# A change to a kernel

A Trainium2 kernel in Tile. Each change is traced through the code before it is run; then its result is given, and at the end why.

## The inputs

From the reference program:

~~~python
D_MODEL = 2048
BATCH = 1
SEQ = 512
DEPTH = 1
GRID_W = 64
CTX_LEN = 256
CHUNK = 128
ROWS_PER_CHUNK = CHUNK // GRID_W
MIX_W = D_MODEL
A_WIDTH = MIX_W // 2
A_HEADS = 8
A_HEAD_DIM = A_WIDTH // A_HEADS
B_WIDTH = MIX_W - A_WIDTH
B_HEADS = 4
B_DV = B_WIDTH // B_HEADS
B_DK = B_DV // 2
B_KEY_W = B_HEADS * B_DK
GATE_RANK = 16
GATE_TAU = 16.0
FFN_HIDDEN = -(-8 * D_MODEL // (3 * 256)) * 256
P_IN = 2 * A_WIDTH + 2 * B_KEY_W + 2 * B_WIDTH + 2 * GATE_RANK
EPS = 1e-6
kernel_name = 'hybrid_gmlp_gla_prefix_dit'
_drawn_inputs = setup_inputs
def setup_inputs(seed: int = 0) -> dict:
    key = jax.random.key(seed)
    ks = iter(jax.random.split(key, 32))
    f32 = jnp.float32
    def nrm(shape, scale=1.0):
        return jax.random.normal(next(ks), shape, f32) * scale
    def gain(shape):
        return 1.0 + nrm(shape, 0.05)
    L = DEPTH
    return {
        'x': nrm((BATCH, SEQ, D_MODEL)),
        'c': nrm((BATCH, D_MODEL)),
        'ctx': nrm((BATCH, CTX_LEN, D_MODEL)),
        'c_ctx': nrm((D_MODEL,)),
        'w_mod': nrm((L, D_MODEL, 6 * D_MODEL), 0.5 * D_MODEL ** -0.5),
        'b_mod': nrm((L, 6 * D_MODEL), 0.01),
        'g_pre_mix': gain((L, D_MODEL)),
        'g_post_mix': gain((L, D_MODEL)),
        'g_pre_ffn': gain((L, D_MODEL)),
        'g_post_ffn': gain((L, D_MODEL)),
        'w_in': nrm((L, D_MODEL, P_IN), D_MODEL ** -0.5),
        'gmlp_ln_g': gain((L, A_WIDTH)),
        'gmlp_ln_b': nrm((L, A_WIDTH), 0.01),
        'gmlp_ws': nrm((L, A_HEADS, CHUNK, CHUNK), CHUNK ** -0.5),
        'gmlp_bs': gain((L, A_HEADS, CHUNK)),
        'gla_wd2_fwd': nrm((L, GATE_RANK, B_KEY_W), GATE_RANK ** -0.5),
        'gla_bd_fwd': nrm((L, B_KEY_W), 0.1),
        'gla_wd2_bwd': nrm((L, GATE_RANK, B_KEY_W), GATE_RANK ** -0.5),
        'gla_bd_bwd': nrm((L, B_KEY_W), 0.1),
        'gla_out_g': gain((L, B_WIDTH)),
        'w_out': nrm((L, MIX_W, D_MODEL), MIX_W ** -0.5),
        'w_ffn_in': nrm((L, D_MODEL, 2 * FFN_HIDDEN), D_MODEL ** -0.5),
        'w_ffn_out': nrm((L, FFN_HIDDEN, D_MODEL), FFN_HIDDEN ** -0.5),
    }
def setup_inputs(seed=0):
    import zlib
    import numpy as np
    out = dict(_drawn_inputs(seed))
    spreads = {}
    factors = {'ctx': 2.773,
     'c_ctx': 4.233,
     'b_mod': 3.519,
     'g_post_mix': 3.499,
     'g_pre_ffn': 2.853,
     'g_post_ffn': 3.79,
     'gmlp_ln_g': 6.208,
     'gmlp_ln_b': 64.0,
     'gmlp_bs': 6.447,
     'gla_wd2_fwd': 3.473,
     'gla_bd_fwd': 8.0,
     'gla_wd2_bwd': 2.837,
     'gla_bd_bwd': 8.0,
     'gla_out_g': 6.951}
    for name, (base, spread) in spreads.items():
        noise = np.random.default_rng([zlib.crc32(name.encode()), seed]).standard_normal(out[name].shape)
        drawn = base * np.exp(spread * noise) if base else spread * noise
        out[name] = __import__('jax').numpy.asarray(drawn.astype(out[name].dtype))
    for name, factor in factors.items():
        out[name] = (out[name] * factor).astype(out[name].dtype)
    return out
~~~

## The kernel

This version passes the check below. Parts that the changes do not touch are left out, as marked.

~~~python
from contextlib import ExitStack
import numpy as np
import concourse.bass as bass
import concourse.tile as tile
from concourse import mybir
from concourse._compat import with_exitstack
F32 = mybir.dt.float32
F32R = mybir.dt.float32r
BF16 = mybir.dt.bfloat16
U8 = mybir.dt.uint8
I32 = mybir.dt.int32
AF = mybir.ActivationFunctionType
ALU = mybir.AluOpType
AX = mybir.AxisListType
P = 128
D = 2048
KT = D // P
SEQ = 512
NT = SEQ // P
CTX = 256
NC = CTX // P
HID = 5632
HB = 4
EPS = 1e-6
QSCALE = 128.0 ** -0.5
OU, OV, OQ, OK, OVV, OG, OD = 0, 1024, 2048, 2560, 3072, 4096, 5120
LEVELS = (64, 32, 16, 8, 4, 2, 1)
NS = 44
NF = 33
def host_constants():
    j = np.arange(P)[:, None]
    i = np.arange(P)[None, :]
    eye = (j == i).astype(np.float32)
    mats = np.concatenate(
        [eye, (j <= i) / 16.0, (j >= i) / 16.0, np.ones((P, P))],
        axis=1,
    ).astype(np.float32)
    masks = [((j // (2 * s) == i // (2 * s)) & (j // s != i // s)) for s in LEVELS]
    return np.ascontiguousarray(mats), np.ascontiguousarray(np.concatenate(masks, axis=1).astype(np.float32))
class Pump:
    def __init__(self):
        self.q = []
        self.rate = 1.0
        self.credit = 0.0
    def step(self):
        self.credit += self.rate
        n = int(self.credit)
        self.credit -= n
        self.run(n)
    def add(self, gen):
        self.q.append(gen)
    def run(self, n):
        while n > 0 and self.q:
            try:
                next(self.q[0])
                n -= 1
            except StopIteration:
                self.q.pop(0)
    def drain(self):
        while self.q:
            self.run(1000)
@with_exitstack
def trunk_kernel(ctx, tc, cmat, cmask, x, c, ctxt, c_ctx, w_mod, b_mod, g_pre_mix, g_post_mix, g_pre_ffn,
                 g_post_ffn, w_in, ln_g, ln_b, w_s, b_s, wd2_f, bd_f, wd2_b, bd_b, out_g, w_out, w_ffn_in,
                 w_ffn_out, out):
    nc = tc.nc
    V, S, T, G = nc.vector, nc.scalar, nc.tensor, nc.gpsimd
    bg, bgm = Pump(), Pump()
    cp = ctx.enter_context(tc.tile_pool(name="cp", bufs=1))
    stg = ctx.enter_context(tc.tile_pool(name="stg", bufs=1))
    s2 = ctx.enter_context(tc.tile_pool(name="s2", bufs=1))
    pm = ctx.enter_context(tc.tile_pool(name="pm", bufs=1, space=bass.MemoryType.PSUM))
    dr = ctx.enter_context(tc.tile_pool(name="dr", bufs=1, space=bass.MemoryType.DRAM))
    def bank(name, main=True):
        return pm.tile([P, 512], F32, tag="mm" if main else "ms", bufs=6 if main else 2, name=name)
    def slot(name, dt=F32, shape=(P, 512)):
        return s2.tile(list(shape), dt, tag="s2", bufs=NS, name=name)
    def mm(o, l, r, start, stop):
        T.matmul(o, lhsT=l, rhs=r, start=start, stop=stop)
    mats = cp.tile([P, 4 * P], F32, name="mats")
    nc.scalar.dma_start(mats, cmat)
    ident, tri_f, tri_b, ones = (mats[:, i * P:(i + 1) * P] for i in range(4))
    def columns(vs, name, queue):
        vin = slot(name)
        r0 = 0
        for v, n in vs:
            queue.dma_start(vin[r0:r0 + n, :P], v.rearrange("(n p) -> n p", p=P))
            r0 += n
        ps = bank(name + "p", False)
        T.transpose(ps[:, :r0], vin[:r0, :P], ident[:r0, :r0])
        return ps[:, :r0]
    cpair = cp.tile([P, 2 * KT], F32, name="cpair")
    S.activation(cpair, columns(((c[0], 16), (c_ctx, 16)), "cin", nc.sync), AF.Silu)
    vec = cp.tile([P, 48], F32, name="vec")
    cx, cc = cpair[:, :KT], cpair[:, KT:]
    gpm, gpf, outg, lng = (vec[:, a:b] for a, b in ((0, 16), (16, 32), (32, 40), (40, 48)))
    def rstd(ss, n, scale, name, eng=None):
        v = cp.tile([P, n], F32, tag=f"rv{n}", bufs=2, name=name + "v")
        r = cp.tile([P, n], F32, tag=f"rr{n}", bufs=4 if n == 1 else 2, name=name + "r")
        t = cp.tile([P, n], F32, tag=f"rt{n}", bufs=2, name=name + "t")
# ... lines 101 to 103 left out
        for _ in range(3):
            if eng is None:
                newton(v, r, t)
            else:
                eng.tensor_tensor(out=t, in0=r, in1=r, op=ALU.mult)
                eng.tensor_tensor(out=t, in0=t, in1=v, op=ALU.mult)
                eng.tensor_scalar(out=t, in0=t, scalar1=-0.5, scalar2=1.5, op0=ALU.mult, op1=ALU.add)
                eng.tensor_tensor(out=r, in0=t, in1=r, op=ALU.mult)
        return r
    def rstd_sum(ss, name, eng=None):
        s1 = cp.tile([P, 1], F32, tag="s1", bufs=4, name=name + "s")
        V.tensor_reduce(out=s1, in_=ss, axis=AX.X, op=ALU.add)
        return rstd(s1, 1, 1.0 / D, name, eng)
    junk = cp.tile([P, 512], BF16, name="junk")
    def newton(v, r, t):
        V.tensor_tensor(out=t, in0=r, in1=r, op=ALU.mult)
        V.scalar_tensor_tensor(out=t, in0=t, scalar=-0.5, in1=v, op0=ALU.mult, op1=ALU.mult)
        V.scalar_tensor_tensor(out=r, in0=t, scalar=1.5, in1=r, op0=ALU.add, op1=ALU.mult)
    def raw_tile(name):
        return stg.tile([P, 1024], F32, tag="raw", bufs=3, name=name)
    latest = [None]
    def load(dst, src):
        latest[0] = nc.sync.dma_start(dst, src).ins
    def load_behind(dst, src):
        if latest[0] is None:
            nc.sync.dma_start(dst, src)
            return
        with tc.issue_after(latest[0]):
            nc.sync.dma_start(dst, src)
    def mod_pool(pool, nraw, nacc, fetch):
        return (lambda n: pool.tile([P, 1024], F32, tag="rawm", bufs=nraw, name=n),
                lambda n: pool.tile([P, 1024], F32, tag="macc", bufs=nacc, name=n), fetch)
    mod_bg = mod_pool(stg, 3, 1, load_behind)
    def mod_acc(c0, n, parts, cvec, name, tiles, pin=False):
        w = parts * n
        c1, co = c0 // D, c0 % D
        def section(m):
            return m[:, c1 * D:(c1 + parts) * D].rearrange("r (i c) -> r i c", i=parts)[:, :, co:co + n]
        acc = tiles[1](name + "acc")[:, :w]
        G.memset(acc, 0.0)
        nc.scalar.dma_start(acc[0:1, :].rearrange("r (i c) -> r i c", i=parts), section(b_mod[0:1]))
        per = 1024 // w
        for k0 in range(0, KT, per):
            raw = tiles[0](f"{name}w{k0}").rearrange("p (k i c) -> p k i c", k=per, i=parts)
            for j in range(per):
                tiles[2](raw[:, j], section(w_mod[0, (k0 + j) * P:(k0 + j + 1) * P]))
            for j in range(per):
                ins = V.scalar_tensor_tensor(out=acc, in0=raw[:, j].rearrange("p i c -> p (i c)"),
                                             scalar=cvec[:, k0 + j:k0 + j + 1], in1=acc, op0=ALU.mult, op1=ALU.add)
                if pin and k0 + j == 0:
                    tc.keep_in_program_order(ins)
            yield None
        yield acc
    def mod_ab(base, k0, nk, cvec, gv, A, B, name, tiles, pin=False):
        n = f"{name}{k0}"
        for acc in mod_acc(base + k0 * P, nk * P, 2, cvec, n, tiles, pin):
            if acc is None:
                yield
        ps = bank(n + "ps", False)
        for j in range(2 * nk):
            mm(ps[:, j:j + 1], acc[:, j * P:(j + 1) * P], ones[:, 0:1], True, True)
        V.tensor_copy(B[:, k0:k0 + nk], ps[:, 0:nk])
        V.scalar_tensor_tensor(out=A[:, k0:k0 + nk], in0=ps[:, nk:2 * nk], scalar=1.0, in1=gv[:, k0:k0 + nk],
                               op0=ALU.add, op1=ALU.mult)
        yield
    def mod_row(base, cb, grow, dst, name):
        n = f"{name}{cb}"
        for acc in mod_acc(base + cb * 1024, 1024, 1, cx, n, mod_bg):
            if acc is None:
                yield
        for j in range(2):
            b = cb * 2 + j
            gb = slot(n + f"g{j}")
            nc.scalar.dma_start(gb, grow[0:1, b * 512:(b + 1) * 512].to_broadcast([P, 512]))
            ps = bank(n + f"ps{j}", False)
            mm(ps, ones, acc[:, j * 512:(j + 1) * 512], True, True)
            V.tensor_tensor(out=dst[b], in0=ps, in1=gb, op=ALU.mult)
            yield
    def split(src, n, name):
        wh = stg.tile([P, 512], F32R, tag="wh", bufs=4, name=name + "h")
        wl = stg.tile([P, 512], F32R, tag="wl", bufs=4, name=name + "l")
        S.copy(wh[:, :n], src)
        V.tensor_tensor(out=wl[:, :n], in0=src, in1=wh[:, :n].bitcast(F32), op=ALU.subtract)
        return wh, wl
    def pump():
        bg.step()
        bgm.step()
    def stream(w, c0, ncol, nk, name, k_first=0):
        per = 1024 // ncol if ncol in (512, 1024) else 2
        for k0 in range(0, nk, per):
            kk = min(per, nk - k0)
            raw = raw_tile(f"{name}r{k0}")[:, :per * ncol].rearrange("p (k c) -> p k c", k=per)
            r = (k_first + k0) * P
            load(raw[:, :kk, :], w[r:r + kk * P, c0:c0 + ncol].rearrange("(k p) c -> p k c", p=P))
            for j in range(kk):
                yield k0 + j, [split(raw[:, j, o:min(o + 512, ncol)], min(512, ncol - o), f"{name}{k0 + j}_{o}")
                               for o in range(0, ncol, 512)]
                pump()
    def three(o, a, b, start, stop, lhs_first=True):
        mm(o, a[0], b[0], start, False)
        mm(o, a[0], b[1], False, False)
        mm(o, a[1], b[0], False, stop)
    def cut(pair, lo, n):
        return pair[0][:, lo:lo + n], pair[1][:, lo:lo + n]
    xt = [[slot(f"x{t}_{b}") for b in range(4)] for t in range(NT)]
    def load_rows(dst, src, t):
        for b in range(4):
            load(dst[b], src[0, t * P:(t + 1) * P, b * 512:(b + 1) * 512])
    def squares(tok, ss, j):
        for b in range(4):
            if j is None or b % 2 == 0:
                S.activation(junk, tok[b], AF.Square, accum_out=ss[:, b:b + 1])
            else:
                V.scalar_tensor_tensor(out=j, in0=tok[b], scalar=1.0, in1=tok[b], op0=ALU.mult, op1=ALU.mult,
                                       accum_out=ss[:, b:b + 1])
    def normalise(tok, name, first=0):
        rs = []
        diag = slot(name + "d").rearrange("p (t i) -> p t i", i=P) if first else None
        for t in range(len(tok)):
            ss = cp.tile([P, 4], F32, tag="ss", bufs=4, name=f"{name}ss{t}")
            squares(tok[t], ss, None)
            rs.append(rstd_sum(ss, f"{name}{t}"))
            if first:
                V.tensor_scalar(out=diag[:, t, :], in0=ident, scalar1=rs[t], scalar2=None, op0=ALU.mult)
        def scale():
            for b in range(first, 4):
                for t in range(len(tok)):
                    tc.keep_in_program_order(S.mul(tok[t][b], tok[t][b], rs[t]))
        return diag, scale
    def turn(o, tok, k, diag=None):
        for i in range(len(tok)):
            src = tok[i][k // 4][:, (k % 4) * P:(k % 4 + 1) * P]
            if diag is None:
                T.transpose(o[:, i * P:(i + 1) * P], src, ident)
            else:
                mm(o[:, i * P:(i + 1) * P], src, diag[:, i, :], True, True)
    modA = cp.tile([P, KT], F32, name="modA")
    modB = cp.tile([P, KT], F32, name="modB")
    cmodA = cp.tile([P, KT], F32, name="cmodA")
    cmodB = cp.tile([P, KT], F32, name="cmodB")
    fmodA = cp.tile([P, KT], F32, name="fmodA")
    fmodB = cp.tile([P, KT], F32, name="fmodB")
    pp_ctx = ExitStack()
    pp = pp_ctx.enter_context(tc.tile_pool(name="pp", bufs=1))
    kq = [pp.tile([P, 2, 512], F32, name=f"kq{h}") for h in range(HB)]
    dT = pp.tile([65, 512], F32, name="dT")
    G.memset(dT[64:65, :], 1.0)
    dcT = pp.tile([65, CTX], F32, name="dcT")
    G.memset(dcT[64:65, :], 1.0)
    def gate_weights(name):
        raw = raw_tile(name + "r")[:, :512]
        load_behind(raw.rearrange("p (k c) -> p k c", c=32), w_in[0, :, OD:OD + 32].rearrange("(k p) c -> p k c", p=P))
        parts = []
        for i in range(2):
            p = slot(f"{name}{i}", F32R).rearrange("p (k c) -> p k c", c=64)
            src = raw[:, i * 256:(i + 1) * 256].rearrange("p (k c) -> p k c", c=32)
            S.copy(p[:, :, 0:32], src)
            V.tensor_tensor(out=p[:, :, 32:64], in0=src, in1=p[:, :, 0:32].bitcast(F32), op=ALU.subtract)
            parts += [p[:, k, :] for k in range(8)]
        return parts
    def low_rank(o, w, h, start, stop):
        mm(o, w, h[0], start, False)
        mm(o, w, h[1], False, stop)
    hx = []
    def modulated(k):
        ps = bank(f"xT{k}", False)
        turn(ps, xt, k, xdiag if k < 4 else None)
        f = slot(f"hf{k}")
        S.activation(f, ps, AF.Identity, bias=modB[:, k:k + 1], scale=modA[:, k:k + 1])
        hi, lo = slot(f"hxh{k}", F32R), slot(f"hxl{k}", F32R)
        S.copy(hi, f)
        V.tensor_tensor(out=lo, in0=f, in1=hi.bitcast(F32), op=ALU.subtract)
        hx.append((hi, lo))
    def modulate_until(k):
        while len(hx) < min(k, ready[0]):
            modulated(len(hx))
    u_dr = dr.tile([8, P, 512], F32, name="u_dr")
    a_dr = dr.tile([8, P, 512], F32, name="a_dr")
    x1_dr = dr.tile([NT, P, D], F32, name="x1_dr")
    sp_ctx = ExitStack()
    sp = sp_ctx.enter_context(tc.tile_pool(name="sp", bufs=1))
    mod_first = mod_pool(sp, 10, 2, load_behind)
    C0 = OQ + 384
    def land(ps, dst, first, scale=1.0, rows=P):
        if first:
            S.mul(dst, ps[:rows, :], scale)
        else:
            V.scalar_tensor_tensor(out=dst, in0=ps[:rows, :], scalar=scale, in1=dst, op0=ALU.mult, op1=ALU.add)
    def mod_both():
        ps = bank("mbps", False)
# ... lines 294 to 308 left out
        for j, A, B in ((0, modA, modB), (1, cmodA, cmodB)):
# ... lines 310 to 312 left out
    def mods_x():
        for k0, nk in ((2, 2), (4, 4), (8, 4), (12, 4)):
            yield from mod_ab(0, k0, nk, cx, gpm, modA, modB, "mx", mod_first, k0 == 2)
            ready[0] = k0 + nk
            yield
    ready = [2]
    mx = mods_x()
    def mods_until(k):
        while ready[0] < k:
            next(mx, None)
    def mods_ahead(n):
        for _ in range(n):
            next(mx, None)
# ... lines 326 to 334 left out
    def first_weights(k):
        if k < KT and k not in w0:
            raw = raw_tile(f"w0r{k}")[:, :640]
            load(raw, w_in[0, k * P:(k + 1) * P, C0:C0 + 640])
            w0[k] = (split(raw[:, 0:128], 128, f"w0q{k}"), split(raw[:, 128:640], 512, f"w0k{k}"))
# ... lines 340 to 343 left out
    for ka, kb in ((0, 4), (4, 8), (8, KT)):
        first, last = ka == 0, kb == KT
        acc_k = [bank(f"k{h}") for h in range(HB)]
        acc_q = bank("q3")
        acc_d = bank("d")
        for k in range(ka, kb):
            mods_until(k + 1)
            modulate_until(k + 2)
            first_weights(k)
            wq, wk = w0.pop(k)
            st, sp_ = k == ka, k == kb - 1
            for h in range(HB):
                three(acc_k[h], cut(wk, h * P, P), hx[k], st, sp_)
            three(acc_q, cut(wq, 0, P), hx[k], st, sp_)
            low_rank(acc_d[:64, :], wd[k], hx[k], st, sp_)
            mods_ahead(2)
        for h in range(HB):
            land(acc_k[h], kq[h][:, 0, :], first)
        land(acc_q, kq[3][:, 1, :], first, QSCALE)
# ... lines 363 to 381 left out
    hc_ctx = ExitStack()
    hcp = hc_ctx.enter_context(tc.tile_pool(name="hcp", bufs=1))
    hc = [None] * KT
    def ctx_mod():
        for k0 in range(0, KT, 4):
            kn = max(k0, 2)
            yield from mod_ab(0, kn, k0 + 4 - kn, cc, gpm, cmodA, cmodB, "mc", mod_bg)
            for kb in (k0 // 2, k0 // 2 + 1):
                ps = bank(f"xcp{kb}", False)
                f = slot(f"xcT{kb}")
                for j in range(2):
                    k = 2 * kb + j
                    c = slice(j * CTX, (j + 1) * CTX)
                    turn(ps[:, c], xcn, k)
                    S.activation(f[:, c], ps[:, c], AF.Identity, bias=cmodB[:, k:k + 1], scale=cmodA[:, k:k + 1])
                hi = hcp.tile([P, 512], F32R, name=f"hch{kb}")
                lo = hcp.tile([P, 512], F32R, name=f"hcl{kb}")
                S.copy(hi, f)
                V.tensor_tensor(out=lo, in0=f, in1=hi.bitcast(F32), op=ALU.subtract)
                for j in range(2):
                    hc[2 * kb + j] = cut((hi, lo), j * CTX, CTX)
                yield
    xcn = [[hcp.tile([P, 512], F32, name=f"xc{t}_{b}") for b in range(4)] for t in range(NC)]
# ... lines 405 to 407 left out
    bgm.add(ctx_mod())
    bg.rate, bgm.rate = 0.75, 1.7
    def block_ws(w, c0, nb, name, hook=None):
        accs = [bank(f"{name}a{b}") for b in range(nb)]
        for k, (wp,) in stream(w, c0, nb * P, KT, name):
            for b in range(nb):
                three(accs[b], cut(wp, b * P, P), hx[k], k == 0, k == KT - 1)
            if hook:
                hook(k)
        return accs
    for b, ps in enumerate(block_ws(w_in[0], OU + 512, 4, "u1")):
        ev = slot(f"ue{b}")
        S.activation(ev, ps, AF.Gelu_apprx_tanh)
        nc.scalar.dma_start(u_dr[4 + b], ev)
    def block_as(w, c0, name):
        accs = [bank(f"{name}a{t}") for t in range(NT)]
        for k, (wp,) in stream(w, c0, 512, KT, name):
            for t in range(NT):
                three(accs[t], cut(hx[k], t * P, P), wp, k == 0, k == KT - 1)
        return accs
    def gating(g, vt):
        mv = cp.tile([P, NT, 4, 2], F32, tag="mv", bufs=2, name=f"mv{g}")
        for t in range(NT):
            for h in range(4):
                st6 = cp.tile([P, 6], F32, tag="st6", bufs=4, name=f"st{g}_{t}_{h}")
                V.bn_stats(out=st6, in_=vt[t][:, h * P:(h + 1) * P])
                V.bn_aggr(out=mv[:, t, h, :], in_=st6)
        yield
        r = rstd(mv[:, :, :, 1].rearrange("p t h -> p (t h)"), 16, 1.0, f"ln{g}")
        nb = cp.tile([P, 16], F32, tag="nb", bufs=2, name=f"nb{g}")
        V.scalar_tensor_tensor(out=nb, in0=mv[:, :, :, 0].rearrange("p t h -> p (t h)"), scalar=-1.0, in1=r,
                               op0=ALU.mult, op1=ALU.mult)
        for t in range(NT):
            for h in range(4):
                vs = vt[t][:, h * P:(h + 1) * P]
                i = t * 4 + h
                S.activation(vs, vs, AF.Identity, bias=nb[:, i:i + 1], scale=r[:, i:i + 1])
            yield
        lnb = slot(f"lnb{g}")
        nc.scalar.dma_start(lnb, ln_b[0:1, g * 512:(g + 1) * 512].to_broadcast([P, 512]))
        bsr = slot(f"bsr{g}")
        nc.scalar.dma_start(bsr[0:1, :], b_s[0:1, g * 4:(g + 1) * 4, :].rearrange("o h i -> o (h i)"))
        wsr = slot(f"wsr{g}")
        nc.scalar.dma_start(wsr.rearrange("p (h j) -> p h j", j=P),
                            w_s[0, g * 4:(g + 1) * 4].rearrange("h i j -> i h j"))
        ps = bank(f"wsp{g}", False)
        for h in range(4):
            T.transpose(ps[:, h * P:(h + 1) * P], wsr[:, h * P:(h + 1) * P], ident)
        wsT = slot(f"wsT{g}")
        S.copy(wsT, ps)
        yield
        ps = bank(f"cb{g}", False)
        for h in range(4):
            r = ps[:, h * P:(h + 1) * P]
            mm(r, lnb[:, h * P:(h + 1) * P], wsT[:, h * P:(h + 1) * P], True, False)
            mm(r, ones[0:1, :], bsr[0:1, h * P:(h + 1) * P], False, True)
        cb = slot(f"cbs{g}")
        V.tensor_copy(cb, ps)
        yield
        for h in range(4):
            hh = g * 4 + h
            ps = bank(f"mx{g}_{h}", False)
            for t in range(NT):
                mm(ps[:, t * P:(t + 1) * P], vt[t][:, h * P:(h + 1) * P], wsT[:, h * P:(h + 1) * P], True, True)
            ut = slot(f"ul{hh}")
            nc.sync.dma_start(ut, u_dr[hh])
            mt = slot(f"mt{hh}")
            V.scalar_tensor_tensor(out=mt.rearrange("p (n i) -> p n i", i=P),
                                   in0=ps.rearrange("p (n i) -> p n i", i=P), scalar=lng[:, hh:hh + 1],
                                   in1=cb[:, h * P:(h + 1) * P].unsqueeze(1).to_broadcast([P, NT, P]),
                                   op0=ALU.mult, op1=ALU.add)
            V.tensor_tensor(out=mt, in0=mt, in1=ut, op=ALU.mult)
            nc.sync.dma_start(a_dr[hh], mt)
            yield
    bg.rate = 1.0
    for g in range(2):
        vt = []
        for t, ps in enumerate(block_as(w_in[0], OV + g * 512, f"v{g}")):
            ev = slot(f"v{g}_{t}")
            S.activation(ev, ps, AF.Gelu_apprx_tanh)
            vt.append(ev)
        bg.add(gating(g, vt))
    bgm.drain()
    def mods_ffn_in():
        for k0 in range(0, KT, 4):
            yield from mod_ab(3 * D, k0, 4, cx, gpf, fmodA, fmodB, "mf", mod_bg)
    bgm.add(mods_ffn_in())
    bgm.rate = 0.6
    ckT = [slot(f"ckT{i}") for i in range(2)]
    cacc = [bank(f"ck{i}") for i in range(HB)]
    cd = bank("cd")
    wd = gate_weights("wdc")
    for k, (wp,) in stream(w_in[0], OK, 512, KT, "ck"):
        st, sp = k == 0, k == KT - 1
        for h in range(HB):
            three(cacc[h][:, :CTX], cut(wp, h * P, P), hc[k], st, sp)
        low_rank(cd[:64, :CTX], wd[k], hc[k], st, sp)
    for h in range(HB):
        S.copy(ckT[h // 2][:, (h % 2) * CTX:(h % 2 + 1) * CTX], cacc[h][:, :CTX])
    V.tensor_copy(dcT[:64, :], cd[:64, :CTX])
    cvacc = [[bank(f"cv{t}_{g}") for g in range(2)] for t in range(NC)]
    for k, ws in stream(w_in[0], OVV, 1024, KT, "cv"):
        for t in range(NC):
            xh, xl = cut(hc[k], t * P, P)
            for a, p in ((xh, 0), (xh, 1), (xl, 0)):
                for g in range(2):
                    mm(cvacc[t][g], a, ws[g][p], k == 0 and a is xh and p == 0, k == KT - 1 and a is xl)
    cv = [[slot(f"cvv{t}_{g}") for g in range(2)] for t in range(NC)]
    for t in range(NC):
# ... lines 517 to 520 left out
    gl = gl_ctx.enter_context(tc.tile_pool(name="gl", bufs=1))
    mask8 = gl.tile([P, len(LEVELS) * P], U8, name="mask8")
    for o in (0, 512):
        n = min(512, len(LEVELS) * P - o)
        mf = slot(f"mf{o}")
        nc.scalar.dma_start(mf[:, :n], cmask[:, o:o + n])
        V.tensor_copy(mask8[:, o:o + n], mf[:, :n])
    wd2 = gl.tile([65, 2, 512], F32, name="wd2")
    G.memset(wd2, 0.0)
    for r in (0, 32):
        nc.scalar.dma_start(wd2[r:r + 16, 0, :], wd2_f[0])
        nc.scalar.dma_start(wd2[r + 16:r + 32, 1, :], wd2_b[0])
    nc.scalar.dma_start(wd2[64:65, 0, :], bd_f[0:1, :])
    nc.scalar.dma_start(wd2[64:65, 1, :], bd_b[0:1, :])
    sini = gl.tile([P, HB, 2, 256], F32, name="sini")
    def la_tile(name):
        return gl.tile([P, 512], F32, tag="la", bufs=3, name=name)
    def lvl_tile(name):
        return gl.tile([P, 2, 512], F32, tag="lv", bufs=2, name=name)
    def log_decay(dsrc, h, p, name):
        ps = bank(name + "z", False)
        for j in range(2):
            t = 2 * p + j
            mm(ps[:, j * 256:(j + 1) * 256], dsrc[:, t * P:(t + 1) * P], wd2[:, :, h * P:(h + 1) * P], True, True)
        la = la_tile(name)
        S.activation(la, ps, AF.Abs)
        S.activation(la, la, AF.Exp, scale=-1.0)
        S.activation(la, la, AF.Ln, bias=1.0)
        V.scalar_tensor_tensor(out=la, in0=ps, scalar=0.0, in1=la, op0=ALU.min, op1=ALU.subtract)
        return la
    def keyed(b, dr_, nch, kT, dst):
        b3 = b.rearrange("p (n i) -> p n i", i=P)
        d3 = dst.rearrange("p (n i) -> p n i", i=P)
        e = P - 1 if dr_ == 0 else 0
        V.tensor_tensor(out=d3, in0=b3[:, :, e:e + 1].to_broadcast([P, nch, P]), in1=b3, op=ALU.subtract)
        S.activation(dst, dst, AF.Exp)
        V.tensor_tensor(out=dst, in0=dst, in1=kT, op=ALU.mult)
    def ctx_state(h):
        la = log_decay(dcT, h, 0, f"lac{h}")
        yield
        bc = gl.tile([P, 2, CTX], F32, tag="bc", bufs=1, name=f"bc{h}")
        ps = bank(f"bcp{h}", False)
        for d_, tri in ((0, tri_f), (1, tri_b)):
            for t in range(NC):
                mm(ps[:, d_ * CTX + t * P:d_ * CTX + (t + 1) * P], la[:, t * 256 + d_ * P:t * 256 + (d_ + 1) * P], tri,
                   True, True)
        S.copy(bc.rearrange("p a b -> p (a b)"), ps)
        dec = cp.tile([P, 2], F32, tag="cdec", bufs=2, name=f"cdec{h}")
        S.activation(dec[:, 0:1], bc[:, 0, CTX - 1:CTX], AF.Exp)
        S.activation(dec[:, 1:2], bc[:, 1, 0:1], AF.Exp)
        yield
        kk = lvl_tile(f"ckk{h}")
        kT = ckT[h // 2][:, (h % 2) * CTX:(h % 2 + 1) * CTX]
        for d_ in range(2):
            keyed(bc[:, d_, :], d_, NC, kT, kk[:, d_, :CTX])
        yield
        ps = bank(f"ckt{h}", False)
        for d_ in range(2):
            for t in range(NC):
                T.transpose(ps[:, (d_ * 2 + t) * P:(d_ * 2 + t + 1) * P], kk[:, d_, t * P:(t + 1) * P], ident)
        kt = la_tile(f"cktok{h}")
        S.copy(kt, ps)
        yield
        g, o = h // 2, (h % 2) * 256
        for d_, order in ((0, (0, 1)), (1, (1, 0))):
            ps = bank(f"cst{h}_{d_}", False)
            for i, t in enumerate(order):
                mm(ps[:, i * 256:(i + 1) * 256], kt[:, (d_ * 2 + t) * P:(d_ * 2 + t + 1) * P], cv[t][g][:, o:o + 256],
                   True, True)
            sv = sini[:, h, d_, :]
            S.copy(sv, ps[:, 0:256])
            V.scalar_tensor_tensor(out=sv, in0=sv, scalar=dec[:, d_:d_ + 1], in1=ps[:, 256:512], op0=ALU.mult,
                                   op1=ALU.add)
            yield
    def exp_tables():
        tc.keep_in_program_order(S.preload_act_table_set("natural_log_exp_and_others"))
    vv = [[slot(f"vv{t}_{g}") for g in range(2)] for t in range(NT)]
    head = [None] * HB
    head_done = [False] * HB
    def gla_scores(h):
        kT, qT = kq[h][:, 0, :], kq[h][:, 1, :]
        bx = gl.tile([P, 2, 512], F32, tag="bx", bufs=2, name=f"bx{h}")
        la = []
        for p in range(2):
            la.append(log_decay(dT, h, p, f"la{h}_{p}"))
            yield
        for d_, tri in ((0, tri_f), (1, tri_b)):
            ps = bank(f"bp{h}_{d_}", False)
            for t in range(NT):
                mm(ps[:, t * P:(t + 1) * P], la[t // 2][:, (t % 2) * 256 + d_ * P:(t % 2) * 256 + (d_ + 1) * P], tri,
                   True, True)
            S.copy(bx[:, d_, :], ps)
            yield
        bf, bb = bx[:, 0, :], bx[:, 1, :]
        sT = gl.tile([P, NT, P], F32, tag="sT", bufs=2, name=f"sT{h}")
        ps = bank(f"s0{h}", False)
        for t in range(NT):
            mm(ps[:, t * P:(t + 1) * P], kT[:, t * P:(t + 1) * P], qT[:, t * P:(t + 1) * P], True, True)
        V.scalar_tensor_tensor(out=sT, in0=ps.rearrange("p (n i) -> p n i", i=P), scalar=2.0,
                               in1=ident.unsqueeze(1).to_broadcast([P, NT, P]), op0=ALU.mult, op1=ALU.mult)
        yield
        for li, s in enumerate(LEVELS):
            nb = 512 // (2 * s)
            lv = lvl_tile(f"lv{h}_{s}")
            def half(ap, i):
                return ap.rearrange("p (n two i) -> p n two i", two=2, i=s)[:, :, i, :]
            A, B = (lambda ap: half(ap, 0)), (lambda ap: half(ap, 1))
            rf = A(bf)[:, :, s - 1:s].to_broadcast([P, nb, s])
            rb = B(bb)[:, :, 0:1].to_broadcast([P, nb, s])
            V.tensor_tensor(out=A(lv[:, 0, :]), in0=rf, in1=A(bf), op=ALU.subtract)
            V.tensor_tensor(out=B(lv[:, 0, :]), in0=rb, in1=B(bb), op=ALU.subtract)
            V.tensor_tensor(out=A(lv[:, 1, :]), in0=A(bb), in1=rb, op=ALU.subtract)
            V.tensor_tensor(out=B(lv[:, 1, :]), in0=B(bf), in1=rf, op=ALU.subtract)
            S.activation(lv, lv, AF.Exp)
            V.tensor_tensor(out=lv, in0=lv, in1=kq[h], op=ALU.mult)
            yield
            ps = bank(f"s{h}_{s}", False)
            for t in range(NT):
                mm(ps[:, t * P:(t + 1) * P], lv[:, 0, t * P:(t + 1) * P], lv[:, 1, t * P:(t + 1) * P], True, True)
            V.copy_predicated(sT, mask8[:, li * P:(li + 1) * P].unsqueeze(1).to_broadcast([P, NT, P]),
                              ps.rearrange("p (n i) -> p n i", i=P))
            yield
        head[h] = (bx, sT)
    def gla_states(h):
        g, o = h // 2, (h % 2) * 256
        kT, qT = kq[h][:, 0, :], kq[h][:, 1, :]
        bx, sT = head[h]
        bf, bb = bx[:, 0, :], bx[:, 1, :]
        dec = cp.tile([P, 2, NT], F32, tag="dec", bufs=2, name=f"dec{h}")
        S.activation(dec[:, 0, :], bf.rearrange("p (n i) -> p n i", i=P)[:, :, P - 1], AF.Exp)
        S.activation(dec[:, 1, :], bb.rearrange("p (n i) -> p n i", i=P)[:, :, 0], AF.Exp)
        kk = lvl_tile(f"kk{h}")
        keyed(bf[:, 0:384], 0, 3, kT[:, 0:384], kk[:, 0, 0:384])
        yield
        keyed(bb[:, 128:512], 1, 3, kT[:, 128:512], kk[:, 1, 0:384])
        yield
        stt = gl.tile([P, 2, 3, 256], F32, tag="st", bufs=1, name=f"st{h}")
        for d_, order in ((0, (0, 1, 2)), (1, (3, 2, 1))):
            ps = bank(f"ktp{h}_{d_}", False)
            for i in range(3):
                T.transpose(ps[:, i * P:(i + 1) * P], kk[:, d_, i * P:(i + 1) * P], ident)
            kt = la_tile(f"ktok{h}_{d_}")
            S.copy(kt[:, :384], ps[:, :384])
            yield
            prev = sini[:, h, d_, :]
            for n, t in enumerate(order):
                i = t - d_
                ps = bank(f"stp{h}_{d_}_{n}", False)
                mm(ps[:, :256], kt[:, i * P:(i + 1) * P], vv[t][g][:, o:o + 256], True, True)
                V.scalar_tensor_tensor(out=stt[:, d_, n, :], in0=prev, scalar=dec[:, d_, t:t + 1], in1=ps[:, :256],
                                       op0=ALU.mult, op1=ALU.add)
                prev = stt[:, d_, n, :]
                yield
        qt = gl.tile([P, 2, 512], F32, tag="qt", bufs=1, name=f"qt{h}")
        S.activation(qt, bx, AF.Exp)
        for d_ in range(2):
            V.tensor_tensor(out=qt[:, d_, :], in0=qt[:, d_, :], in1=qT, op=ALU.mult)
        yield
        for e in range(2):
            ps = bank(f"o{h}_{e}", False)
            for t in range(NT):
                r = ps[:, t * P:(t + 1) * P]
                eo = slice(e * P, (e + 1) * P)
                sf = sini[:, h, 0, eo] if t == 0 else stt[:, 0, t - 1, eo]
                sb = sini[:, h, 1, eo] if t == NT - 1 else stt[:, 1, NT - 2 - t, eo]
                mm(r, vv[t][g][:, o + e * P:o + (e + 1) * P], sT[:, t, :], True, False)
                mm(r, sf, qt[:, 0, t * P:(t + 1) * P], False, False)
                mm(r, sb, qt[:, 1, t * P:(t + 1) * P], False, True)
            S.copy(kq[h][:, e, :], ps)
            yield
        sq = lvl_tile(f"sq{h}")
        S.activation(sq, kq[h], AF.Square)
        ps = bank(f"ms{h}", False)
        for e in range(2):
            mm(ps, ones, sq[:, e, :], e == 0, e == 1)
        rr = lvl_tile(f"rr{h}")
        V.tensor_scalar(out=rr[:, 0, :], in0=ps, scalar1=1.0 / 256.0, scalar2=EPS, op0=ALU.mult, op1=ALU.add)
        S.activation(sq[:, 0, :], rr[:, 0, :], AF.Ln)
# ... lines 699 to 701 left out
        for e in range(2):
            V.scalar_tensor_tensor(out=kq[h][:, e, :], in0=kq[h][:, e, :], scalar=outg[:, 2 * h + e:2 * h + e + 1],
                                   in1=rr[:, 1, :], op0=ALU.mult, op1=ALU.mult)
        head_done[h] = True
        yield
    bg.drain()
    exp_tables()
    for h in range(HB):
        bg.add(ctx_state(h))
    bg.add(gla_scores(0))
    bg.rate, bgm.rate = 2.4, 0.6
    for g in range(2):
        for t, ps in enumerate(block_as(w_in[0], OVV + g * 512, f"vv{g}")):
            S.copy(vv[t][g], ps)
        if g == 0:
            bg.add(gla_states(0))
            bg.add(gla_scores(1))
            bg.add(gla_states(1))
            bg.add(gla_scores(2))
        else:
            bg.add(gla_states(2))
            bg.add(gla_scores(3))
            bg.add(gla_states(3))
    yT = [None] * KT
    def to_parts(src, k):
        hi = slot(f"yh{k}", F32R)
        lo = slot(f"yl{k}", F32R)
        S.copy(hi, src)
        V.tensor_tensor(out=lo, in0=src, in1=hi.bitcast(F32), op=ALU.subtract)
        yT[k] = (hi, lo)
    def reload_a(k):
        if 6 <= k < 14:
            t = slot(f"ya{k - 6}")
            nc.sync.dma_start(t, a_dr[k - 6])
            to_parts(t, k - 6)
    for g in range(2):
        accs = block_ws(w_in[0], OG + g * 512, 4, f"g{g}", reload_a if g == 1 else None)
        evs = []
        for b, ps in enumerate(accs):
            ev = slot(f"ge{g}_{b}")
            S.activation(ev, ps, AF.Silu)
            evs.append(ev)
        if g == 0:
            exp_tables()
        while not (head_done[2 * g] and head_done[2 * g + 1]):
            bg.run(1)
        for b, ev in enumerate(evs):
            k = g * 4 + b
            V.tensor_tensor(out=ev, in0=ev, in1=kq[k // 2][:, k % 2, :], op=ALU.mult)
            to_parts(ev, 8 + k)
    bg.drain()
    bgm.drain()
    gl_ctx.close()
    pp_ctx.close()
    fp = ctx.enter_context(tc.tile_pool(name="fp", bufs=1))
    def fslot(name, dt=F32):
        return fp.tile([P, 512], dt, tag="f", bufs=NF, name=name)
    gate = [slot(f"gm{b}") for b in range(4)]
    def mods_out():
        for b in range(2):
            yield from mod_row(2 * D, b, g_post_mix, gate, "m2")
    bgm.add(mods_out())
    bgm.rate = 1.2
    oss = cp.tile([P, NT, 4], F32, name="oss")
# ... lines 766 to 768 left out
    def project(cg, toks, name):
        accs = [bank(f"{name}{t}") for t in toks]
        for k, (wp,) in stream(w_out[0], cg * 512, 512, KT, name):
            for i, t in enumerate(toks):
                three(accs[i], cut(yT[k], t * P, P), wp, k == 0, k == KT - 1)
        for i, t in enumerate(toks):
            S.activation(junk, accs[i], AF.Square, accum_out=oss[:, t, cg:cg + 1])
            yo[t][cg] = fslot(f"yo{t}{cg}")
            V.tensor_tensor(out=yo[t][cg], in0=accs[i], in1=gate[cg], op=ALU.mult)
    def residual(t):
        r = rstd_sum(oss[:, t, :], f"or{t}", G)
        s4 = cp.tile([P, 4], F32, tag="ss", bufs=4, name=f"fs{t}")
# ... lines 781 to 788 left out
        for b in range(4):
            V.tensor_scalar(out=yo[t][b], in0=yo[t][b], scalar1=r, scalar2=None, op0=ALU.mult)
    def make_h2(half):
        o = half * 256
        for k0 in range(0, KT, 2):
# ... lines 794 to 809 left out
    for half in range(2):
# ... lines 811 to 816 left out
    def mods_ffn():
        for b in range(4):
            gate2[b] = slot(f"gf{b}")
        for b in range(2):
            yield from mod_row(5 * D, b, g_post_ffn, gate2, "m5")
    def ffn_in(gi, part, cols=((0, 512),)):
        accs = [bank(f"f{gi}{part}{b}") for b in range(4)]
        for c0, n in cols:
            for k, (wp,) in stream(w_ffn_in[0], part * HID + gi * 512, 512, KT, f"f{gi}{part}_{c0}_"):
                for b in range(4):
                    three(accs[b][:, c0:c0 + n], cut(wp, b * P, P), cut((h2h[k], h2l[k]), c0, n), k == 0, k == KT - 1)
        return accs
    def hidden(gi):
        at, gT = [], []
        for b, ps in enumerate(ffn_in(gi, 0, ((0, 256), (256, 256)) if gi == 0 else ((0, 512),))):
# ... lines 832 to 834 left out
        for b, ps in enumerate(ffn_in(gi, 1)):
# ... lines 836 to 866 left out
        for k0 in (0, 2):
# ... lines 868 to 875 left out
    for t in range(NT):
        fss = cp.tile([P, 4], F32, tag="ss", bufs=4, name=f"fss{t}")
# ... lines 878 to 893 left out
_INS = ['x', 'c', 'ctx', 'c_ctx', 'w_mod', 'b_mod', 'g_pre_mix', 'g_post_mix', 'g_pre_ffn', 'g_post_ffn', 'w_in',
        'gmlp_ln_g', 'gmlp_ln_b', 'gmlp_ws', 'gmlp_bs', 'gla_wd2_fwd', 'gla_bd_fwd', 'gla_wd2_bwd', 'gla_bd_bwd',
        'gla_out_g', 'w_out', 'w_ffn_in', 'w_ffn_out']
_OUTS = [((1, 512, 2048), 'float32')]
def kernel(**inputs):
# ... lines 899 to 903 left out
    for name, a in [('cmat', mats), ('cmask', masks)] + [(n, inputs[n]) for n in _INS]:
        a = np.ascontiguousarray(a)
        arrays[f"in_{name}_dram"] = a
        args.append(nc.dram_tensor(f"in_{name}_dram", a.shape, mybir.dt.from_np(a.dtype), kind="ExternalInput").ap())
    for i, (shape, dtype) in enumerate(_OUTS):
        dt = mybir.dt.from_np(np.dtype(dtype))
        args.append(nc.dram_tensor(f"out_{i}_dram", shape, dt, kind="ExternalOutput").ap())
# ... lines 911 to 916 left out
~~~

## The check

Each version is built for the chip and then run in the instruction-level simulator with its race detector on. The run must end, and the outputs must be finite and agree with the reference within bounds. A version can fail by a data race, a semaphore race, a deadlock, NaN or inf, wrong values, a read of memory that it has not written, or a refusal by the build. The simulator fills memory that was never written with NaN and refuses most reads of bytes that still belong to an earlier tile. Tile gives a tile its slot at its first write; tiles of one tag take their slots in the order in which the code first writes them, while other ready work may be reordered; a deadlock over slots is found when the kernel is built.

## Change 1, to the kernel above

~~~diff
--- before.py
+++ after.py
@@ -37,9 +37,11 @@
     ).astype(np.float32)
     masks = [((j // (2 * s) == i // (2 * s)) & (j // s != i // s)) for s in LEVELS]
     return np.ascontiguousarray(mats), np.ascontiguousarray(np.concatenate(masks, axis=1).astype(np.float32))
+WAIT = object()
 class Pump:
     def __init__(self):
-        self.q = []
+        self.lanes = [[], []]
+        self.turn = 0
         self.rate = 1.0
         self.credit = 0.0
     def step(self):
@@ -47,17 +49,26 @@
         n = int(self.credit)
         self.credit -= n
         self.run(n)
-    def add(self, gen):
-        self.q.append(gen)
+    def add(self, gen, lane=0):
+        self.lanes[lane].append(gen)
     def run(self, n):
-        while n > 0 and self.q:
+        idle = 0
+        while n > 0 and idle < len(self.lanes):
+            lane = self.lanes[self.turn]
+            self.turn = (self.turn + 1) % len(self.lanes)
+            if not lane:
+                idle += 1
+                continue
             try:
-                next(self.q[0])
-                n -= 1
+                waits = next(lane[0]) is WAIT
             except StopIteration:
-                self.q.pop(0)
+                lane.pop(0)
+                waits = False
+            else:
+                n -= not waits
+            idle = idle + 1 if waits else 0
     def drain(self):
-        while self.q:
+        while any(self.lanes):
             self.run(1000)
 @with_exitstack
 def trunk_kernel(ctx, tc, cmat, cmask, x, c, ctxt, c_ctx, w_mod, b_mod, g_pre_mix, g_post_mix, g_pre_ffn,
@@ -76,7 +87,7 @@
     def slot(name, dt=F32, shape=(P, 512)):
         return s2.tile(list(shape), dt, tag="s2", bufs=NS, name=name)
     def mm(o, l, r, start, stop):
-        T.matmul(o, lhsT=l, rhs=r, start=start, stop=stop)
+        return T.matmul(o, lhsT=l, rhs=r, start=start, stop=stop)
     mats = cp.tile([P, 4 * P], F32, name="mats")
     nc.scalar.dma_start(mats, cmat)
     ident, tri_f, tri_b, ones = (mats[:, i * P:(i + 1) * P] for i in range(4))
@@ -154,14 +165,18 @@
                     tc.keep_in_program_order(ins)
             yield None
         yield acc
-    def mod_ab(base, k0, nk, cvec, gv, A, B, name, tiles, pin=False):
+    def mod_ab(base, k0, nk, cvec, gv, A, B, name, tiles, pin=False, late=0):
         n = f"{name}{k0}"
         for acc in mod_acc(base + k0 * P, nk * P, 2, cvec, n, tiles, pin):
             if acc is None:
                 yield
+        for _ in range(late):
+            yield
         ps = bank(n + "ps", False)
         for j in range(2 * nk):
-            mm(ps[:, j:j + 1], acc[:, j * P:(j + 1) * P], ones[:, 0:1], True, True)
+            ins = mm(ps[:, j:j + 1], acc[:, j * P:(j + 1) * P], ones[:, 0:1], True, True)
+            if late and j == 0:
+                tc.keep_in_program_order(ins)
         V.tensor_copy(B[:, k0:k0 + nk], ps[:, 0:nk])
         V.scalar_tensor_tensor(out=A[:, k0:k0 + nk], in0=ps[:, nk:2 * nk], scalar=1.0, in1=gv[:, k0:k0 + nk],
                                op0=ALU.add, op1=ALU.mult)
@@ -171,12 +186,13 @@
         for acc in mod_acc(base + cb * 1024, 1024, 1, cx, n, mod_bg):
             if acc is None:
                 yield
+        yield
         for j in range(2):
             b = cb * 2 + j
             gb = slot(n + f"g{j}")
             nc.scalar.dma_start(gb, grow[0:1, b * 512:(b + 1) * 512].to_broadcast([P, 512]))
             ps = bank(n + f"ps{j}", False)
-            mm(ps, ones, acc[:, j * 512:(j + 1) * 512], True, True)
+            tc.keep_in_program_order(mm(ps, ones, acc[:, j * 512:(j + 1) * 512], True, True))
             V.tensor_tensor(out=dst[b], in0=ps, in1=gb, op=ALU.mult)
             yield
     def split(src, n, name):
@@ -385,7 +401,7 @@
     def ctx_mod():
         for k0 in range(0, KT, 4):
             kn = max(k0, 2)
-            yield from mod_ab(0, kn, k0 + 4 - kn, cc, gpm, cmodA, cmodB, "mc", mod_bg)
+            yield from mod_ab(0, kn, k0 + 4 - kn, cc, gpm, cmodA, cmodB, "mc", mod_bg, late=2)
             for kb in (k0 // 2, k0 // 2 + 1):
                 ps = bank(f"xcp{kb}", False)
                 f = slot(f"xcT{kb}")
@@ -426,6 +442,13 @@
                 three(accs[t], cut(hx[k], t * P, P), wp, k == 0, k == KT - 1)
         return accs
     def gating(g, vt):
+        lnb = slot(f"lnb{g}")
+        nc.scalar.dma_start(lnb, ln_b[0:1, g * 512:(g + 1) * 512].to_broadcast([P, 512]))
+        bsr = slot(f"bsr{g}")
+        nc.scalar.dma_start(bsr[0:1, :], b_s[0:1, g * 4:(g + 1) * 4, :].rearrange("o h i -> o (h i)"))
+        wsr = slot(f"wsr{g}")
+        nc.scalar.dma_start(wsr.rearrange("p (h j) -> p h j", j=P),
+                            w_s[0, g * 4:(g + 1) * 4].rearrange("h i j -> i h j"))
         mv = cp.tile([P, NT, 4, 2], F32, tag="mv", bufs=2, name=f"mv{g}")
         for t in range(NT):
             for h in range(4):
@@ -443,13 +466,6 @@
                 i = t * 4 + h
                 S.activation(vs, vs, AF.Identity, bias=nb[:, i:i + 1], scale=r[:, i:i + 1])
             yield
-        lnb = slot(f"lnb{g}")
-        nc.scalar.dma_start(lnb, ln_b[0:1, g * 512:(g + 1) * 512].to_broadcast([P, 512]))
-        bsr = slot(f"bsr{g}")
-        nc.scalar.dma_start(bsr[0:1, :], b_s[0:1, g * 4:(g + 1) * 4, :].rearrange("o h i -> o (h i)"))
-        wsr = slot(f"wsr{g}")
-        nc.scalar.dma_start(wsr.rearrange("p (h j) -> p h j", j=P),
-                            w_s[0, g * 4:(g + 1) * 4].rearrange("h i j -> i h j"))
         ps = bank(f"wsp{g}", False)
         for h in range(4):
             T.transpose(ps[:, h * P:(h + 1) * P], wsr[:, h * P:(h + 1) * P], ident)
@@ -490,7 +506,7 @@
     bgm.drain()
     def mods_ffn_in():
         for k0 in range(0, KT, 4):
-            yield from mod_ab(3 * D, k0, 4, cx, gpf, fmodA, fmodB, "mf", mod_bg)
+            yield from mod_ab(3 * D, k0, 4, cx, gpf, fmodA, fmodB, "mf", mod_bg, late=1)
     bgm.add(mods_ffn_in())
     bgm.rate = 0.6
     ckT = [slot(f"ckT{i}") for i in range(2)]
@@ -598,6 +614,8 @@
     head = [None] * HB
     head_done = [False] * HB
     def gla_scores(h):
+        while h > 1 and not head_done[h - 2]:
+            yield WAIT
         kT, qT = kq[h][:, 0, :], kq[h][:, 1, :]
         bx = gl.tile([P, 2, 512], F32, tag="bx", bufs=2, name=f"bx{h}")
         la = []
@@ -619,12 +637,12 @@
         V.scalar_tensor_tensor(out=sT, in0=ps.rearrange("p (n i) -> p n i", i=P), scalar=2.0,
                                in1=ident.unsqueeze(1).to_broadcast([P, NT, P]), op0=ALU.mult, op1=ALU.mult)
         yield
-        for li, s in enumerate(LEVELS):
+        def half(ap, s, i):
+            return ap.rearrange("p (n two i) -> p n two i", two=2, i=s)[:, :, i, :]
+        def weigh(s):
+            lv = lvl_tile(f"lv{h}_{s}")
             nb = 512 // (2 * s)
-            lv = lvl_tile(f"lv{h}_{s}")
-            def half(ap, i):
-                return ap.rearrange("p (n two i) -> p n two i", two=2, i=s)[:, :, i, :]
-            A, B = (lambda ap: half(ap, 0)), (lambda ap: half(ap, 1))
+            A, B = (lambda ap: half(ap, s, 0)), (lambda ap: half(ap, s, 1))
             rf = A(bf)[:, :, s - 1:s].to_broadcast([P, nb, s])
             rb = B(bb)[:, :, 0:1].to_broadcast([P, nb, s])
             V.tensor_tensor(out=A(lv[:, 0, :]), in0=rf, in1=A(bf), op=ALU.subtract)
@@ -633,15 +651,23 @@
             V.tensor_tensor(out=B(lv[:, 1, :]), in0=B(bf), in1=rf, op=ALU.subtract)
             S.activation(lv, lv, AF.Exp)
             V.tensor_tensor(out=lv, in0=lv, in1=kq[h], op=ALU.mult)
+            return lv
+        lv = weigh(LEVELS[0])
+        yield
+        for li, s in enumerate(LEVELS):
+            nxt = weigh(LEVELS[li + 1]) if li + 1 < len(LEVELS) else None
             yield
             ps = bank(f"s{h}_{s}", False)
             for t in range(NT):
                 mm(ps[:, t * P:(t + 1) * P], lv[:, 0, t * P:(t + 1) * P], lv[:, 1, t * P:(t + 1) * P], True, True)
             V.copy_predicated(sT, mask8[:, li * P:(li + 1) * P].unsqueeze(1).to_broadcast([P, NT, P]),
                               ps.rearrange("p (n i) -> p n i", i=P))
+            lv = nxt
             yield
         head[h] = (bx, sT)
     def gla_states(h):
+        while head[h] is None:
+            yield WAIT
         g, o = h // 2, (h % 2) * 256
         kT, qT = kq[h][:, 0, :], kq[h][:, 1, :]
         bx, sT = head[h]
@@ -708,20 +734,14 @@
     exp_tables()
     for h in range(HB):
         bg.add(ctx_state(h))
-    bg.add(gla_scores(0))
+    for h in range(HB):
+        bg.add(gla_scores(h), 1)
     bg.rate, bgm.rate = 2.4, 0.6
     for g in range(2):
         for t, ps in enumerate(block_as(w_in[0], OVV + g * 512, f"vv{g}")):
             S.copy(vv[t][g], ps)
-        if g == 0:
-            bg.add(gla_states(0))
-            bg.add(gla_scores(1))
-            bg.add(gla_states(1))
-            bg.add(gla_scores(2))
-        else:
-            bg.add(gla_states(2))
-            bg.add(gla_scores(3))
-            bg.add(gla_states(3))
+        bg.add(gla_states(2 * g))
+        bg.add(gla_states(2 * g + 1))
     yT = [None] * KT
     def to_parts(src, k):
         hi = slot(f"yh{k}", F32R)
~~~

### Trace

**1. The hunks in order.**
- `Pump`: two lanes, a persistent `turn`, and `WAIT` yields that cost no credit.
- `mm` now returns its instruction.
- `mod_ab`: `late` idle yields, and the first matmul pinned. `mod_row`: one idle yield, matmuls pinned. These touch tags `macc` and `ms`.
- `ctx_mod` passes `late=2`; `mods_ffn_in` passes `late=1`.
- `gating`: the three loads `lnb`, `bsr`, `wsr` move to the front (tag `s2`).
- `gla_scores`: a gate on `head_done[h - 2]`, and `weigh` runs one level ahead (tag `lv`, bufs=2).
- `gla_states`: a gate on `head[h]`.
- The adds: all scores on lane 1; ctx states and gla states on lane 0.

**2. `gating` loads.** Are the bytes written before use? `lnb`, `bsr[0:1]` and `wsr` are each filled by a DMA under the same name before the transposes and the `cb` matmuls read them. The three `s2` tiles per group only live longer. The total over 44 slots cannot be formed, because left-out parts allocate from that tag.

**3. Late yields and pins.** Is `acc` still valid after the idle yields? `macc` has one buffer, and a later `acc` is first written only after this generator's matmuls, since `bgm` is a single sequential lane here. The data is unchanged. The exact effect of `keep_in_program_order` is not printed, so nothing rests on it.

**4. `bx`, `sT` and `la`.** Can the lanes over-subscribe these? `bx` and `sT` have two buffers, and `while h > 1 and not head_done[h - 2]` holds head h until head h-2 has finished, so at most two are live. For `la` (three buffers), lane 1 holds two at most, from `log_decay` to the second `bp` step. Lane 0 holds one: `la` dies at `bcp` before `kt` is made, and one `kt` dies at `n=2` before the next. The sum is three, so this closes.

**5. `weigh` in isolation.** `lv` for level 0 is made, then step w_i writes L(i+1) and step m_i reads L_i. Two slots carry this: m_0 frees L0 and L2 takes its place. No matmul of m_i depends on L(i+1). Alone it closes, but both slots are occupied after every w step. Lane 0 draws from the same two slots: `kk` in `ctx_state`, and `kk`, `sq` and `rr` in `gla_states`. The bank order of tag `ms` must therefore be checked with it.

**6. `kk` against w.** Suppose `kk` is written just after w_i. It waits for L_i, which m_i frees. The strict alternation puts m_i's bank before the transposes of `kk`, whose first bank comes one or two lane-0 steps later. Bank order agrees with slot order, so this closes.

**7. `sq` against w.** The last step of `gla_states` is different, because within one step it has:
`sq = lvl_tile(f"sq{h}")`, `S.activation(sq, kq[h], AF.Square)`, `ps = bank(f"ms{h}", False)`, `mm(ps, ones, sq[:, e, :], ...)`.
The first write of bank `ms{h}` needs `sq`. If L_i and L(i+1) are both live, `sq` needs m_i's matmuls. Those first write bank `s..`, which comes later in the same tag `ms` than bank `ms{h}`. That is a cycle. Does this alignment occur?

**8. Start of the alternation.** Lane 1 of `bg` is empty until the scores are added. After any lane-0 step, `turn` is 1. On emptying, lane 1 idles, lane 0 idles and `turn` is again 1. `gating` has run on lane 0, so after `bg.drain()` lane 1 moves first. A round is one lane-1 turn followed by one lane-0 turn, and the boundaries between `run` calls do not disturb it. A `StopIteration` uses a turn but no credit.

**9. Lengths.** `ctx_state` yields 6 times: `log_decay`, `bcp`, `kk`, `ckt`, two `cst`. With the stop that is 7 turns, so four heads use lane-0 turns 1–28. `gla_scores` yields 2+2+1+1+14=20, or 21 turns with the stop. `gla_states` yields 2 keyed, 2×(1+3), 1 `qt`, 2 `o` and 1 last, which is 14 in the printed lines, or 15 turns with the stop. The first 16 pumps at 2.4 give about 38 steps, roughly 20 rounds, so `gla_states(0)` and `(1)` are queued before lane 0 runs dry.

**10. Heads 0 and 1.** Scores(0) takes lane-1 turns 1–21 and scores(1) takes 22–42. States(0) takes lane-0 turns 29–42, with `head[0]` set at turn 21. Its `sq` step is lane-0 turn 42. In that round lane 1 has just stopped scores(1), so no lane-1 `lv` tile is pending. This one closes.

**11. Heads 1 and 2.** `head_done[0]` is set at lane-0 turn 42, so scores(2) starts at lane-1 turn 43 without a `WAIT`. States(0) stops at lane-0 turn 43. States(1) runs 44–57, with `sq` at turn 57. Lane-1 turn 57 comes just before it and is scores(2) step 57−42=15. Steps 1–6 are the two `la`, two `bp`, `s0` and the first `weigh`; then w0=7, m0=8, w1=9, m1=10, w2=11, m2=12, w3=13, m3=14, w4=15. So w4 has just run. L4 and L5 (s=4 and s=2) hold both `lv` slots, and m4, m5 come later in the code.

**12. The left-out lines 699–701.** They lie after the `sq` and `rr` lines of that step. If they held an extra yield, states(0) would finish one turn later, scores(2) would start one turn later (turn 44), and states(1)'s `sq` would fall on turn 58, again step 15. The alignment stands either way.

**13. The cycle.** `sq1` must take a slot of L4 or L5. L4 is freed by the matmuls into bank `s2_4`, L5 by those into bank `s2_2`. Both banks follow bank `ms1` in tag `ms`, and tiles of one tag are first written in code order. Bank `ms1` is first written by `mm(ps, ones, sq[:, e, :], ...)`, which needs `sq1`. Reordering other ready work cannot release it. The old single queue finished each head's scores before its states, so no `lv` of another generator was pending there.

**14. Weighing.** The bytes read are all written under the right names, and the gates protect `bx` and `sT`. The fault is the two-slot `lv` tag combined with the order of the `ms` banks. It follows from the fixed alternation rather than from timing, and a slot deadlock is reported when the kernel is built. The forecast is a deadlock.

Verdict before the run: it deadlocks (chance of passing: 6 in 100).

### Result

The version deadlocked.

~~~text
DeadlockException: Deadlock detected!
Tile mf12acc_6180 (needed by I-6181, InstMemset from kernel.py::154) is waiting for a slot of tag 'macc' of pool 'stg' (bufs=1); all of that tag's slots are held by mf8acc_5081.
Tile sq1_5653 (needed by I-5654, InstActivation from kernel.py::718) is waiting for a slot of tag 'lv' of pool 'gl' (bufs=2); all of that tag's slots are held by lv2_2_5630, lv2_4_5549.
Tile mf12w3_6354 (needed by I-6355, InstDMACopy from kernel.py::143) is waiting for a slot of tag 'rawm' of pool 'stg' (bufs=3); all of that tag's slots are held by mf12w0_6183, mf12w1_6260, mf12w2_6325.
Tile wo04_0h_6598 (needed by I-6600, InstTensorCopy from kernel.py::201) is waiting for a slot of tag 'wh' of pool 'stg' (bufs=4); all of that tag's slots are held by wo00_0h_6515, wo01_0h_6537, wo02_0h_6558, wo03_0h_6577.
Tile wo0r10_6722 (needed by I-6723, InstDMACopy from kernel.py::137) is waiting for a slot of tag 'raw' of pool 'stg' (bufs=3); all of that tag's slots are held by wo0r4_6596, wo0r6_6639, wo0r8_6679.
If the tiles on a line above must be live at the same time, raise bufs= for their tag or give some of them another tag.
  line 931, in kernel: with tile.TileContext(nc) as tc:
~~~

## Trying a fix

Steps 7, 11 and 13 found it: `sq1_5653` waits for `lv` (bufs=2), held by `lv2_4_5549` and `lv2_2_5630`, whose matmuls need banks after `ms1`. `sq` and `rr` need slots free of `weigh`; the `qt` and `bx` tags have dead ones of equal size.

~~~diff
--- before.py
+++ after.py
@@ -715,10 +715,10 @@
             S.copy(kq[h][:, e, :], ps)
             yield
-        sq = lvl_tile(f"sq{h}")
+        sq = gl.tile([P, 2, 512], F32, tag="qt", bufs=1, name=f"sq{h}")
         S.activation(sq, kq[h], AF.Square)
         ps = bank(f"ms{h}", False)
         for e in range(2):
             mm(ps, ones, sq[:, e, :], e == 0, e == 1)
-        rr = lvl_tile(f"rr{h}")
+        rr = gl.tile([P, 2, 512], F32, tag="bx", bufs=2, name=f"rr{h}")
         V.tensor_scalar(out=rr[:, 0, :], in0=ps, scalar1=1.0 / 256.0, scalar2=EPS, op0=ALU.mult, op1=ALU.add)
         S.activation(sq[:, 0, :], rr[:, 0, :], AF.Ln)
~~~

`sq` waits only for the `o` matmuls that read `qt`; `rr` can take the slot of `bx` of its own head, last read by the `qt` exponential. The gate on `head_done` leaves at most one other `bx` live, so two slots suffice, and no space is added. Only `kk` still shares `lv`, and the bank of m_i precedes its transposes. The remaining risk is a second cycle behind the pinned matmuls, or a late use in lines 699 to 701. Chance of passing: 85 in 100.

The patched version passed the check.

The run confirms that moving `sq` and `rr` out of `lv` is enough for the check; the patched version was not run on a chip. It cures the fault, and the two lanes and the level ahead stay. "waits only for" holds for the slot: `sq` also waits for the copies into `kq[h]`. Given up: `qt` of the next head waits for `sq`, and `bx2` and `bx3` for `rr0` and `rr1`. No run tested either hunk alone.

## Why change 1 failed

Tiles of one tag are first written in code order, a rule that the check states. A bank whose first matmul still waits for a slot therefore holds back every later bank of its tag; here these include the banks of the matmuls that would free that slot. Before the change, one sequential queue and one `lv` tile per level kept `lv` free here. The message's `macc`, `rawm`, `wh` and `raw` lines are likely consequences.

On a chip. The build stops while the instructions are being ordered, so no program exists and nothing reaches a chip.

The trace in hindsight. Steps 11 and 13 decided it. The turn counts 28, 21 and 15 hold on recount, the last for the printed lines.

Step 5 is false in "both slots are occupied after every w step". In the seventh, `nxt` is None, so only the last level's tile is live; the count is six of seven. The conclusion does not depend on it.

Step 12 rested partly on left-out lines, but the two holders in the message agree with either case it considered. Step 2 left the `s2` total open; the message names no wait on `s2`, and the patched version passed.

To carry over. When generators are interleaved and one starts holding two tiles of a shared two-slot tag, run the turns by hand. At each point where the other generator first writes that tag, check whether the matmuls that free a slot use a PSUM bank placed later in code order than the bank that waits.
